# A change to a kernel

A Trainium2 kernel in Tile. Each change is traced through the code before it is run; then its result is given, and at the end why.

## The inputs

From the reference program:

~~~python
D_MODEL = 1024
BATCH = 1
SEQ = 256
DEPTH = 1
HEAD_DIM = 64
N_HEADS = 4
BRANCH_W = N_HEADS * HEAD_DIM
N_BRANCH = 4
Q_BLOCK = 128
CMP_BLOCK = 32
SEL_BLOCK = 64
SEL_TOPK = 16
NSA_WINDOW = 512
SWA_WINDOW = 128
SWA_KV_HEADS = 2
RET_CHUNK = 128
RMS_EPS = 1e-6
LN_EPS = 1e-5
NEG_INF = -1e30
TINY = 1e-30
FORCED_SCORE = 1e4
IN_WIDTHS = (
    BRANCH_W, 6 * HEAD_DIM, 3 * N_HEADS, BRANCH_W,
    BRANCH_W, SWA_KV_HEADS * HEAD_DIM, SWA_KV_HEADS * HEAD_DIM, BRANCH_W,
    BRANCH_W, BRANCH_W, BRANCH_W, BRANCH_W,
    BRANCH_W, BRANCH_W, BRANCH_W, BRANCH_W,
)
IN_W = sum(IN_WIDTHS)
IN_OFFSETS = tuple(int(v) for v in np.cumsum(IN_WIDTHS)[:-1])
DEPTH_2 = 2
N_A_LAYERS = DEPTH_2 // 2
N_B_LAYERS = DEPTH_2 - N_A_LAYERS
CONV_WIDTH = 31
DIFF_HEADS = 8
DIFF_HEAD_DIM = 64
DIFF_V_DIM = 2 * DIFF_HEAD_DIM
ROT_DIM = DIFF_HEAD_DIM // 4
ROPE_THETA = 500000.0
MEM_TOKENS = 256
MEM_HEADS = 4
MEM_HEAD_DIM = D_MODEL // MEM_HEADS
SUBLN_EPS = 1e-5
def setup_inputs(seed=0):
    out = dict(first_inputs(seed))
    for name, value in second_inputs(seed + 1).items():
        if name != "x":
            out[name + "_2"] = value
    return out
def setup_inputs(seed=0):
    import zlib
    import numpy as np
    out = dict(_drawn_inputs(seed))
    spreads = {}
    factors = {'b_ada': 3.063,
     'norm_g': 3.098,
     'cmp_pos': 8.0,
     'sink': 8.0,
     'norm_mix_2': 3.468,
     'norm_mem_2': 8.0,
     'norm_ffn_2': 3.117,
     'norm_final_2': 2.963,
     'conv_b_pw1_2': 5.93,
     'conv_ln_g_2': 2.907,
     'conv_ln_b_2': 5.5,
     'conv_b_pw2_2': 3.209,
     'kv_norm_2': 4.857,
     'diff_lambda_k1_2': 4.685,
     'diff_lambda_k2_2': 5.248,
     'diff_subln_g_2': 6.195}
    for name, (base, spread) in spreads.items():
        noise = np.random.default_rng([zlib.crc32(name.encode()), seed]).standard_normal(out[name].shape)
        drawn = base * np.exp(spread * noise) if base else spread * noise
        out[name] = jnp.asarray(drawn.astype(out[name].dtype))
    for name, factor in factors.items():
        out[name] = (out[name] * factor).astype(out[name].dtype)
    return out
~~~

## The kernel

This version passes the check below. Parts that the changes do not touch are left out, as marked.

~~~python
import math
from contextlib import ExitStack
import numpy as np
import concourse.bass as bass
import concourse.tile as tile
from concourse import mybir
F32 = mybir.dt.float32
F32R = mybir.dt.float32r
I32 = mybir.dt.int32
AF = mybir.ActivationFunctionType
ALU = mybir.AluOpType
AX = mybir.AxisListType
PSUM = bass.MemoryType.PSUM
P = 128
D = 1024
S = 256
HID = 2816
UW = 2048
TINY = 1e-30
NEG = -8e30
LAMBDA_INIT = 0.8 - 0.6 * math.exp(-0.3)
A_Q, A_KV, A_G, A_Z = 0, 256, 640, 652
B_Q, B_K, B_V, B_Z = 908, 1164, 1292, 1420
C_Q, C_K, C_V, C_Z = 1676, 1932, 2188, 2444
D_Q, D_K, D_V, D_Z = 2700, 2956, 3212, 3468
def _cols(*spans):
    return np.concatenate([np.arange(a, a + n) for a, n in spans])
def _win_blocks():
    return [
        ("aq", _cols((A_Q, 256)), 8),
        ("akv", _cols((A_KV + 128, 64), (A_KV + 256, 64), (A_KV, 128)), 8),
        ("dv", _cols((D_V, 256), (A_G, 12)), 4),
        ("v", _cols((A_KV + 192, 64), (A_KV + 320, 64), (B_V, 128), (C_V, 256)), 4),
        ("bq", _cols((B_Q, 64), (B_Q + 128, 64), (B_Q + 64, 64), (B_Q + 192, 64)), 8),
        ("bkck0", _cols((B_K, 128), (C_K, 128)), 8),
        ("ck1cq0", _cols((C_K + 128, 128), (C_Q, 128)), 8),
        ("cq1dk0", _cols((C_Q + 128, 128), (D_K, 128)), 8),
        ("dk1dq0", _cols((D_K + 128, 128), (D_Q, 128)), 8),
        ("dq1", _cols((D_Q + 128, 128)), 8),
        ("zab", _cols((A_Z, 256), (B_Z, 256)), 4),
        ("zcd", _cols((C_Z, 256), (D_Z, 256)), 4),
    ]
_START = "mmm" + "am" * 8 + "mm"
_GATE_AT = "dv"
N_EARLY = _START.count("m")
def _units():
    u = []
    def fm(key, mat, n, cols=None):
        for j in range(0, n, 256):
            u.append((f"{key}{j // 256}", mat, cols, 0, 8, j, min(256, n - j)))
    def tm(key, mat, n, cols=None, nw=512):
        for j in range(0, n, nw):
            for k in range(2):
                u.append((f"{key}{j // nw}k{k}", mat, cols, 4 * k, 4, j, min(nw, n - j)))
    mem = []
    for i in range(2):
        mem += [(f"mv{i}_{n}k{k}", f"mem_w_v{i}", None, 4 * k, 4, 512 * n, 512) for n in range(2) for k in range(2)]
        mem += [(f"mk{i}_{j}", f"mem_w_k{i}", None, 0, 8, 256 * j, 256) for j in range(4)]
    ada = [(f"ada{n}k{k}", "w_ada", None, 4 * k, 4, 512 * n, 512) for n in range(6) for k in range(2)]
    for kind in _START:
        u.append(mem.pop(0) if kind == "m" else ada.pop(0))
    for name, cols, kc in _win_blocks():
        if name == _GATE_AT:
            u += ada
        if kc == 8:
            fm(name, "w_in", len(cols), cols)
        else:
            tm(name, "w_in", len(cols), cols)
    todo = [(i, n) for i in range(4) for n in range(2)]
    br = [(f"br{i}_{n}", f"w_br{i}", None, 0, 2, 512 * n, 512) for i, n in todo]
    for k, (i, n) in enumerate(todo):
        u += [(f"mg{i}_{n}k{h}", f"w_merge{i}", None, 4 * h, 4, 512 * n, 512) for h in range(2)]
        if k > 1:
            u.append(br[k - 2])
    u += br[6:]
    tm("wo", "w_out", D)
    for j in range(4):
        u.append((f"pwa{j}", "w_pw1", None, 0, 8, 256 * j, 256))
        u.append((f"pwg{j}", "w_pw1", None, 0, 8, D + 256 * j, 256))
    u += mem
    tm("pwo", "w_pw2", D)
    def mem_ffn(i):
        tm(f"mq{i}_", f"mem_w_q{i}", D)
        tm(f"mo{i}_", f"mem_w_o{i}", D)
        for j in range(HID // 256):
            u.append((f"fg{i}_{j}", f"ffn_w_gate{i}", None, 0, 8, 256 * j, 256))
            u.append((f"fu{i}_{j}", f"ffn_w_up{i}", None, 0, 8, 256 * j, 256))
            u.append((f"fd{i}_{j}", f"ffn_w_down{i}", None, 2 * j, 2, 0, D))
    mem_ffn(0)
    tm("dk", "diff_w_k", D)
    tm("dqs", "diff_w_q", D)
    tm("dvs", "diff_w_v", D)
    tm("dos", "diff_w_o", D)
    mem_ffn(1)
    return u
UNITS = _units()
UIDX = {u[0]: i for i, u in enumerate(UNITS)}
_COLS = [("c", 8), ("b_ada", 24), ("norm_g", 8), ("b_pw1", 16), ("b_dw", 8), ("w_dw", 256),
# ... lines 99 to 101 left out
COFF, NCOL = {}, 0
# ... lines 103 to 105 left out
_ROWS = ["final_g", "norm_final", "b_pw2", "small"]
ROFF = {n: i for i, n in enumerate(_ROWS)}
_TABS = [("ident", 128), ("cau", 256), ("strict", 128), ("cmpb", 64), ("cmpm", 16), ("invf", 8), ("eye32", 32)]
TOFF, NTAB = {}, 0
# ... lines 110 to 112 left out
def _tables():
# ... lines 114 to 129 left out
    tab["eye32"] = 0.5 * np.tile(np.eye(32), (4, 1))
# ... lines 131 to 139 left out
def _fm(v):
    return np.asarray(v).reshape(-1, P).T
def _arrays(inp):
# ... lines 143 to 149 left out
    for i in range(2):
        for n in ("mem_w_q", "mem_w_k", "mem_w_v", "mem_w_o", "ffn_w_gate", "ffn_w_up", "ffn_w_down"):
            mats[f"{n}{i}"] = g[f"{n}_2"][i]
    w = np.zeros((len(UNITS), P, UW), np.float32)
    for i, (_, m, cols, k0, kc, n0, nw) in enumerate(UNITS):
        a = mats[m][k0 * P:(k0 + kc) * P]
# ... lines 156 to 178 left out
    memt = g["mem_2"][0].reshape(2, P, 8, P).transpose(3, 0, 2, 1).reshape(P, UW)
# ... lines 180 to 184 left out
def body(ctx, tc, a, out, dbg=None):
    nc = tc.nc
    dbg = dbg or {}
    V, A, T, SY = nc.vector, nc.scalar, nc.tensor, nc.sync
    cp = ctx.enter_context(tc.tile_pool(name="cp", bufs=1))
    ring = ctx.enter_context(tc.tile_pool(name="ring", bufs=1))
    acts = ctx.enter_context(tc.tile_pool(name="acts", bufs=1))
    sm = ctx.enter_context(tc.tile_pool(name="sm", bufs=3))
    pm = ctx.enter_context(tc.tile_pool(name="pm", bufs=4, space=PSUM))
    pa = ctx.enter_context(tc.tile_pool(name="pa", bufs=4, space=PSUM))
    dr = ctx.enter_context(tc.tile_pool(name="dr", bufs=1, space=bass.MemoryType.DRAM))
    uid = [0]
    def nm(s):
        uid[0] += 1
        return f"{s}_{uid[0]}"
    def tl(pool, tag, w, bufs=1, dt=F32):
        return pool.tile([P, w], dt, tag=tag, name=nm(tag), bufs=bufs)
    def smt(tag, w, bufs=3):
        return sm.tile([P, w], F32, tag=tag, name=nm(tag), bufs=bufs)
    def mmp():
        return pm.tile([P, 512], F32, tag="mm", name=nm("mm"))
    def atp():
        return pa.tile([P, 512], F32, tag="at", name=nm("at"))
    def dump(name, ap):
        if name in dbg:
            SY.dma_start(dbg[name], ap)
    tabs = cp.tile([P, NTAB], F32, name="tabs")
    cols = cp.tile([P, NCOL], F32, name="cols")
    srow = cp.tile([P, 320], F32, name="srow")
    x = cp.tile([P, 2, D], F32, name="x")
    def tab(n):
        return tabs[:, TOFF[n]:TOFF[n] + dict(_TABS)[n]]
    def col(n, i=0, w=1):
        return cols[:, COFF[n] + i:COFF[n] + i + w]
    ident = tab("ident")
    def bcrow(n):
        t = tl(sm, "bc", D, 2)
        SY.dma_start(t, a["rows"][ROFF[n]:ROFF[n] + 1, :].to_broadcast([P, D]))
        return t
    def raw_unit(key, parts=1):
        i = UIDX[key]
        kc, nw = UNITS[i][4], UNITS[i][6]
        t = tl(ring, "raw", UW, 3)
        step = kc * nw // parts
        for s in range(0, kc * nw, step):
            SY.dma_start(t[:, s:s + step], a["w"][i, :, s:s + step])
            if first:
                first.pop(0)()
        return t, kc, nw
    def split_into(hi, lo, src):
        A.copy(hi, src)
        V.tensor_tensor(lo, src, hi.bitcast(F32), ALU.subtract)
    first = []
    def unit(key, parts=1):
        t, kc, nw = raw_unit(key, parts)
        r = []
        step = D if kc == 8 or kc * nw == D else kc * nw // 2
        for s in range(0, kc * nw, step):
            hi, lo = tl(ring, "whi", D, 5, F32R), tl(ring, "wlo", D, 5, F32R)
            for s2 in range(0, step, 512):
                e2 = min(step, s2 + 512)
                split_into(hi[:, s2:e2], lo[:, s2:e2], t[:, s + s2:s + e2])
            r.append(tuple(z[:, :step].rearrange("p (k n) -> p k n", n=P if kc == 8 else nw) for z in (hi, lo)))
        return r
    def fmv(t):
        return t.rearrange("p (b k t) -> p b k t", b=2, k=8)
    def new_act():
        return fmv(tl(acts, "act", UW, 4, F32R)), fmv(tl(acts, "act", UW, 4, F32R))
    def to_fm(o, act, w):
        (xh, xl), (wh, wl) = act, w
        for k in range(8):
            for i, (w_, x_) in enumerate(((wh, xh), (wh, xl), (wl, xh))):
                T.matmul(o, w_[:, k, :], x_[:, :, k, :], start=k == 0 and i == 0, stop=k == 7 and i == 2)
    def to_tm(o, act, b, ws, nsl=slice(None)):
        xh, xl = act
        tot = sum(w[0].shape[1] for w in ws)
        k = 0
        for wh, wl in ws:
            for kk in range(wh.shape[1]):
                for i, (x_, w_) in enumerate(((xh, wh), (xl, wh), (xh, wl))):
                    T.matmul(o, x_[:, b, k, :], w_[:, kk, nsl], start=k == 0 and i == 0, stop=k == tot - 1 and i == 2)
                k += 1
    def tm_phase(key, act, fin, nb=2):
        for n in range(nb):
            ws = unit(f"{key}{n}k0") + unit(f"{key}{n}k1")
            nw = ws[0][0].shape[2]
            for b in range(2):
                p = mmp()
                to_tm(p[:, :nw], act, b, ws)
                fin(b, n, p)
    MAGIC = 0x5F3759DF - (1 << 22) - (1 << 31)
    def rsqrt(hv, n):
        y = smt(f"rsy{n}", n)
        t = smt(f"rst{n}", n)
        V.tensor_scalar(t.bitcast(I32), hv.bitcast(I32), 1, None, ALU.logical_shift_right)
        V.tensor_scalar(y.bitcast(I32), t.bitcast(I32), -1, MAGIC, ALU.mult, ALU.add)
        for i in range(3):
            if n == 1:
                V.scalar_tensor_tensor(t, y, hv, y, ALU.mult, ALU.mult)
            else:
                V.tensor_tensor(t, y, y, ALU.mult)
                V.tensor_tensor(t, t, hv, ALU.mult)
            y2 = smt(f"rsy{n}", n) if i < 2 else smt(f"rsr{n}", n, 6)
            V.scalar_tensor_tensor(y2, t, 1.5, y, ALU.subtract, ALU.mult)
            y = y2
        return y
    def transposes(srcs):
        p = atp()
        for c, s in enumerate(srcs):
            T.transpose(p[:, c * P:(c + 1) * P], s, ident)
        return p[:, :len(srcs) * P]
    def k_t(p):
        return p.rearrange("p (k t) -> p k t", t=P)
    def chunks(src, c0, n=4):
        return [src[:, (c0 + c) * P:(c0 + c + 1) * P] for c in range(n)]
    class Prep:
        def __init__(self, *gains):
            self.gains, self.acts, self.hv, self.r = gains, None, {}, [None, None]
        def part(self, b, n, stat=True):
            if self.acts is None:
                self.acts = [new_act() for _ in self.gains]
            xb = x[:, b, n * 512:n * 512 + 512]
            p = transposes(chunks(xb, 0))
            for (hi, lo), g in zip(self.acts, self.gains):
                for i in range(4):
                    c, sl = 4 * n + i, slice(i * P, i * P + P)
                    A.activation(hi[:, b, c, :], p[:, sl], AF.Copy, scale=g[:, c:c + 1])
                    V.scalar_tensor_tensor(lo[:, b, c, :], p[:, sl], g[:, c:c + 1], hi[:, b, c, :].bitcast(F32), ALU.mult, ALU.subtract)
            if stat:
                self.stat(b, n)
        def stat(self, b, n, eps=1e-6):
            ss, hv = smt("ss", 1), smt("hv", 1)
            A.activation(tl(sm, "junk", 512, 1), x[:, b, n * 512:n * 512 + 512], AF.Square, accum_out=ss)
            if n == 0:
                V.tensor_scalar(hv, ss, 0.5 / D, 0.5 * eps, ALU.mult, ALU.add)
                self.hv[b] = hv
            else:
                V.scalar_tensor_tensor(hv, ss, 0.5 / D, self.hv[b], ALU.mult, ALU.add)
                self.r[b] = rsqrt(hv, 1)
    def x_stat(b):
        q = Prep()
        q.stat(b, 0)
        q.stat(b, 1)
        return q.r[b]
    def over_partitions(r):
        t = tl(sm, "rbc", 256, 2)
        A.copy(t, transposes([z.to_broadcast([P, P]) for z in r]))
        return t
    def transposed(pool, pieces, bufs=3):
        r = []
        for s in range(0, len(pieces), 4):
            part = pieces[s:s + 4]
            p = transposes(part)
            t = tl(pool, "pt", 512, bufs)
            (A.copy if (s // 4) % 2 == 0 else V.tensor_copy)(t[:, :P * len(part)], p)
            r += chunks(t, 0, len(part))
        return r
    def fin_x(nxt, scale=0.5):
        def fin(b, n, p):
            nsl = slice(n * 512, n * 512 + 512)
            V.scalar_tensor_tensor(x[:, b, nsl], p, scale if isinstance(scale, float) else scale[b], x[:, b, nsl], ALU.mult, ALU.add)
            if nxt is not None:
                nxt.part(b, n)
        return fin
    X_AT = 8
    FMAX = -3.0e38
    kvd = [[dr.tile([P, UW], F32, name=f"kvd{i}{j}") for j in range(2)] for i in range(2)]
    rope = cp.tile([P, 2, 2, 8], F32, name="rope")
    lam = cp.tile([P, 1], F32, name="lam")
    subg = cp.tile([P, 1], F32, name="subg")
    gq = cp.tile([P, 8], F32, name="gq")
    early = ctx.enter_context(ExitStack())
    pz = early.enter_context(tc.tile_pool(name="pz", bufs=1))
    with tc.tile_pool(name="p0", bufs=1) as p0:
        memt = tl(p0, "memt", UW)
        mact = new_act()
        def mem_part(b, h):
            def load():
                o = b * D + 512 * h
                SY.dma_start(memt[:, o:o + 512], a["memt"][:, o:o + 512])
                sl = slice(4 * h, 4 * h + 4)
                split_into(mact[0][:, b, sl], mact[1][:, b, sl], fmv(memt)[:, b, sl])
            return load
        spills, late = [], []
        def mem_units():
            for i in range(2):
                vv = tl(p0, "kst", UW) if i else tl(pz, "mgd", UW)
                vvv = vv.rearrange("p (b n) -> p b n", b=2)
                for n in range(2):
                    ws = unit(f"mv{i}_{n}k0", 1 if i + n else 2)
                    yield
                    ws += unit(f"mv{i}_{n}k1", 1 if i + n else 2)
                    for b in range(2):
                        p = mmp()
                        to_tm(p, mact, b, ws)
                        A.copy(vvv[:, b, n * 512:n * 512 + 512], p)
                    if n == 1:
                        (spills.append if i == 0 else late.append)((kvd[i][1], vv))
                    yield
                for j in range(4):
                    u = unit(f"mk{i}_{j}")
                    if j % 2 == 0:
                        kT = tl(pz, "tm", D, 3)
                    p = mmp()
                    for jj in range(2):
                        to_fm(p[:, jj * 256:jj * 256 + 256], mact, u[jj])
                    o = j % 2 * 512
                    V.tensor_copy(kT[:, o:o + 512], p)
                    spills.append((kvd[i][0][:, 512 * j:512 * j + 512], kT[:, o:o + 512]))
                    yield
        mem_part(0, 0)()
        first += [mem_part(1, 0), mem_part(0, 1), mem_part(1, 1)]
        mem = mem_units()
        n0 = _START.index("a")
        for _ in range(n0):
            next(mem)
        SY.dma_start(cols, a["cols"])
        ct = smt("ct", 8)
        A.activation(ct, col("c", 0, 8), AF.Tanh, scale=0.5)
        V.scalar_tensor_tensor(ct, ct, 1.0, col("c", 0, 8), ALU.add, ALU.mult)
        csil = cp.tile([P, 8], F32, name="csil")
        V.tensor_copy(csil, ct)
        mod = cp.tile([P, 24], F32, name="mod")
        xT = tl(p0, "xT", UW)
        xTv = fmv(xT)
        pada = [None]
        def ada_unit(n, k2):
            t = raw_unit(f"ada{n}k{k2}")[0].rearrange("p (k n) -> p k n", k=4)
            if k2 == 0:
                pada[0] = atp()
# ... lines 415 to 417 left out
            if k2 == 1:
                rowt = tl(sm, "xs", 512, 3)
                A.copy(rowt, pada[0])
                p = transposes(chunks(rowt, 0))
                m4 = smt("m4", 4)
                V.tensor_reduce(m4, p.rearrange("p (c g i) -> p c g i", c=4, g=4)[:, :, :, 0], AX.X, ALU.add)
                V.scalar_tensor_tensor(mod[:, 4 * n:4 * n + 4], m4, 0.5, col("b_ada", 4 * n, 4), ALU.mult, ALU.add)
        def x_rows():
            for b in range(2):
                xs = tl(p0, "xn", D, 2)
                V.tensor_scalar(xs, x[:, b, :], x_stat(b), None, ALU.mult)
                for c0 in (0, 4):
                    A.copy(xTv[:, b, c0:c0 + 4, :], k_t(transposes(chunks(xs, c0))))
        def h_rows():
            gs = cp.tile([P, 8], F32, name="gs")
            V.scalar_tensor_tensor(gs, mod[:, 8:16], 1.0, col("norm_g", 0, 8), ALU.add, ALU.mult)
            for c in range(8):
                V.tensor_scalar(xTv[:, :, c, :], xTv[:, :, c, :], gs[:, c:c + 1], mod[:, c:c + 1], ALU.mult, ALU.add)
                if c % 2:
                    sl = slice(c - 1, c + 1)
                    for b in range(2):
                        split_into(hact[0][:, b, sl, :], hact[1][:, b, sl, :], xTv[:, b, sl, :])
        hact = new_act()
        ia = 0
        for i, kind in enumerate(_START[n0:]):
            if i == 1:
                SY.dma_start(tabs, a["tabs"])
            if i == X_AT:
                SY.dma_start(x.rearrange("p b n -> p (b n)"), a["x"])
                x_rows()
            if kind == "m":
                next(mem)
                continue
            ada_unit(ia // 2, ia % 2)
            ia += 1
            if ia == 8:
                h_rows()
        for o, i in late:
            SY.dma_start(o, i)
        dump("mod", mod)
        dump("h", xT)
        SY.dma_start(srow, a["rows"][ROFF["small"]:ROFF["small"] + 1, 0:320].to_broadcast([P, 320]))
        posi = cp.tile([P, 2], I32, name="posi")
        SY.dma_start(posi, a["posn"])
        posf = cp.tile([P, 2], F32, name="posf")
        V.tensor_copy(posf, posi)
        ang, turns = smt("ang", 16), smt("turns", 16)
        for b in range(2):
            V.tensor_scalar(ang[:, b * 8:b * 8 + 8], tab("invf"), posf[:, b:b + 1], None, ALU.mult)
        BIGC = float(1.5 * 2 ** 23)
        V.tensor_scalar(turns, ang, float(1.0 / (2 * math.pi)), BIGC, ALU.mult, ALU.add)
        V.tensor_scalar(turns, turns, BIGC, None, ALU.subtract)
        rest, left = 2 * math.pi, ang
        for bits in (7, 7, 7, None):
            if bits is None:
                c = float(np.float32(rest))
            else:
                q = 2.0 ** (math.floor(math.log2(rest)) - bits)
                c = math.floor(rest / q) * q
# ... lines 477 to 497 left out
    with tc.tile_pool(name="p1", bufs=1) as p1:
        nsat = tl(sm, "bc", D, 2)
        SY.dma_start(nsat, a["bias"][:, :D])
        nsab = nsat.rearrange("p (h k) -> p h k", h=4)
        f2 = lambda: tl(p1, "f2", 512, 5).rearrange("p (c t) -> p c t", c=2)
        qk = {}
        vt = p1.tile([P, 2, 512], F32, name="vt")
        dvt = p1.tile([P, 2, 268], F32, name="dvt")
        def fm_unit(key):
            p = mmp()
            for j, w in enumerate(unit(key + "0")):
                to_fm(p[:, j * 256:j * 256 + 256], hact, w)
            return p
        p = fm_unit("aq")
        qk["aq"] = f2()
        A.copy(qk["aq"].rearrange("p c t -> p (c t)"), p)
        p = fm_unit("akv")
        kw = qk["akw"] = f2()
        A.copy(kw[0:64, 0, :], p[0:64, 0:256])
        V.tensor_copy(kw[64:128, 1, :], p[64:128, 0:256])
        A.copy(kw[64:128, 0, :], p[0:64, 0:256])
        V.tensor_copy(kw[0:64, 1, :], p[64:128, 0:256])
        ac = tl(p1, "t2", 512, 5).rearrange("p (j c) -> p j c", c=16)
        V.memset(ac, 0.0)
        for hf in (slice(0, 64), slice(64, 128)):
            o = hf.start // 8
            V.tensor_tensor(ac[hf, :, o:o + 8].rearrange("p j c -> p c j"), p[hf, 256:512].rearrange("p (c j) -> p c j", c=8),
# ... lines 525 to 528 left out
        V.tensor_scalar(gq, mod[:, 16:24], 0.25, None, ALU.mult)
        tm_phase("dv", hact, lambda b, n, p: A.copy(dvt[:, b, :], p[:, :268]), 1)
        tm_phase("v", hact, lambda b, n, p: A.copy(vt[:, b, :], p), 1)
        p = atp()
        for i in range(4):
            w1 = tl(sm, "xs", 512, 3)
            SY.dma_start(w1, a["w1"][:, i * 512:i * 512 + 512])
            for j in range(8):
                T.matmul(p[:16, :64], ac[:, 8 * i + j, :], w1[:, j * 64:j * 64 + 64], start=i + j == 0, stop=i == 3 and j == 7)
        csa = tl(p1, "t2", 512, 5)
        csa, ct = csa[:, :64], csa[:, 64:128]
# ... lines 540 to 543 left out
        cs = p1.tile([P, 4, 32], F32, name="cs")
# ... lines 545 to 549 left out
        kc = p1.tile([P, 8], F32, name="kc")
# ... lines 551 to 553 left out
        vcbd = p1.tile([P, 256], F32, name="vcbd")
# ... lines 555 to 562 left out
        def fin_z(i):
            def fin(b, n, p):
                z = p1.tile([P, 512], F32, name=nm("z"))
                zt = tl(p1, "t2", 512, 5)
                A.activation(zt, p, AF.Tanh, scale=0.5)
                V.scalar_tensor_tensor(z, zt, 1.0, p, ALU.add, ALU.mult)
                sz[i][b], sz[i + 1][b] = z[:, :256], z[:, 256:]
            return fin
        tm_phase("zab", hact, fin_z(0), 1)
        tm_phase("zcd", hact, fin_z(2), 1)
        tg = p1.tile([P, 2, 12], F32, name="tg")
        A.activation(tg, dvt[:, :, 256:268], AF.Tanh, scale=0.5)
        yh, yl = (tl(acts, "act", UW, 4, F32R).rearrange("p (i b k t) -> p i b k t", i=4, b=2, k=2) for _ in range(2))
        def finish_branch(i, b, o, sc):
            y = tl(p1, "y", 256, 2)
            V.scalar_tensor_tensor(y, o, sc, sz[i][b], ALU.mult, ALU.mult)
            dump(f"y{i}{b}", y)
            split_into(yh[:, i, b], yl[:, i, b], k_t(transposes(chunks(y, 0, 2))))
        def t2():
            return tl(p1, "t2", 512, 5)
        def half(i):
            return slice(64 * i, 64 * i + 64)
        def nsa(b):
            nk = P * (b + 1)
            qs = slice(b * P, b * P + P)
            m, nmx, den = smt("m", 12), smt("nmx", 12), smt("den", 12)
            e = []
            pc = [atp(), atp()]
            for h in range(4):
                T.matmul(pc[h % 2][:, (h // 2) * 8:(h // 2) * 8 + 8], qk["aq"][half(h % 2), h // 2, qs], kc[half(h % 2), :])
            scv = smt("sc_", 32).rearrange("p (h j) -> p h j", h=4)
            cb = tab("cmpb").rearrange("p (b h j) -> p b h j", b=2, h=4)
            for hh in range(2):
                V.tensor_tensor(scv[:, hh::2, :], pc[hh][:, :16].rearrange("p (h j) -> p h j", h=2), cb[:, b, hh::2, :], ALU.add)
            mc = smt("mc", 4)
            V.tensor_reduce(mc, scv, AX.X, ALU.max)
            V.tensor_tensor(scv, scv, mc[:, :, None].to_broadcast([P, 4, 8]), ALU.subtract)
            ec = tl(p1, "ec", 128, 2)
            V.memset(ec, 0.0)
            ecv = ec.rearrange("p (h j) -> p h j", h=4)[:, :, 0:8]
            A.activation(ecv, scv, AF.Exp, scale=0.125)
            V.tensor_tensor(ecv, ecv, tab("cmpm").rearrange("p (b j) -> p b j", b=2)[:, b, None, :].to_broadcast([P, 4, 8]), ALU.mult)
            denv = den.rearrange("p (h r) -> p h r", h=4)
            V.tensor_reduce(denv[:, :, 0], ecv, AX.X, ALU.add)
            for h in range(4):
                p = atp()
                pv = p[:, :2 * nk].rearrange("p (r k) -> p r k", r=2)
                T.matmul(pv, qk["aq"][half(h % 2), h // 2, qs], kw[half(h % 2), :, :nk])
                sv = t2()[:, :2 * nk].rearrange("p (r k) -> p r k", r=2)
                for r in range(2):
                    V.tensor_tensor_reduce(out=sv[:, r], in0=pv[:, r], in1=nsab[:, h, 256 - nk:], scale=1.0, scalar=FMAX,
                                           op0=ALU.add, op1=ALU.max, accum_out=m[:, 3 * h + 1 + r:3 * h + 2 + r])
                V.tensor_scalar(nmx[:, 3 * h + 1:3 * h + 3], m[:, 3 * h + 1:3 * h + 3], -0.125, None, ALU.mult)
                for r in range(2):
                    i = 3 * h + 1 + r
                    A.activation(sv[:, r], sv[:, r], AF.Exp, bias=nmx[:, i:i + 1], scale=0.125, accum_out=den[:, i:i + 1])
                e.append(sv)
            rd, gsc = smt("rd", 12), smt("gsc", 12)
            V.tensor_scalar(rd, den, TINY, None, ALU.max)
            V.reciprocal(rd, rd)
            V.scalar_tensor_tensor(gsc, tg[:, b], 1.0, rd, ALU.add, ALU.mult)
            gv = gsc.rearrange("p (h r) -> p h r", h=4)
            V.tensor_tensor(ecv, ecv, gv[:, :, 0:1].to_broadcast([P, 4, 8]), ALU.mult)
            pct = tl(p1, "pct", P, 2)
            A.copy(pct, transposes([ec]))
            o = atp()
            T.matmul(o[:, :256], pct, vcbd, start=True, stop=False, skip_group_check=True)
            for h in range(4):
                for r in range(2):
                    i = 3 * h + 1 + r
                    V.tensor_scalar(e[h][:, r], e[h][:, r], gsc[:, i:i + 1], None, ALU.mult)
            todo = [(h, r, kb) for h in range(4) for r in range(2) for kb in range(b + 1)]
            pts = transposed(p1, [e[h][:, r, kb * P:(kb + 1) * P] for h, r, kb in todo])
            for n, ((h, r, kb), pt) in enumerate(zip(todo, pts)):
                T.matmul(o[:, half(h)], pt, vt[:, kb, half(r)], start=False, stop=n == len(todo) - 1, skip_group_check=True)
            finish_branch(0, b, o[:, :256], 0.5)
        def scores(qn, kn, b, half_of, chunk_of, kchunk_of):
            nk = P * (b + 1)
            ps, n, r = [atp(), atp()], [0, 0], []
            for h in range(4):
                hf = half_of(h)
                o = ps[hf][:, n[hf] * 256:n[hf] * 256 + nk]
                n[hf] += 1
                T.matmul(o, qk[qn][half(hf), chunk_of(h), b * P:b * P + P], qk[kn][half(hf), kchunk_of(h), :nk])
                r.append(o)
            return r
        def weigh(b, av, col_of):
            todo = [(h, kb) for h in range(4) for kb in range(b + 1)]
            pts = transposed(p1, [av[h][:, kb * P:(kb + 1) * P] for h, kb in todo])
            o = atp()
            for (h, kb), pt in zip(todo, pts):
                c = col_of(h)
                T.matmul(o[:, half(h)], pt, vt[:, kb, c:c + 64], start=kb == 0, stop=kb == b)
            return o[:, :256]
        def h_d(t):
            return t.rearrange("p (h d) -> p h d", d=64)
        def swa(b):
# ... lines 660 to 663 left out
            for h in range(4):
                s = t2()[:, :nk]
                V.tensor_tensor_reduce(out=s, in0=ps[h], in1=swab[:, h, 256 - nk:], scale=1.0, scalar=FMAX, op0=ALU.add,
                                       op1=ALU.max, accum_out=m[:, h:h + 1])
                e.append(s)
            V.scalar_tensor_tensor(m[:, 4:8], m[:, 0:4], 0.125, srow[:, 0:4], ALU.mult, ALU.max)
            V.tensor_scalar(nmx[:, 0:4], m[:, 4:8], -1.0, None, ALU.mult)
# ... lines 671 to 681 left out
        def stick(b):
# ... lines 683 to 685 left out
            for h in range(4):
# ... lines 687 to 697 left out
                V.scalar_tensor_tensor(t[:, 256:256 + nk], t[:, :nk], 1.0, sf[:, 1:nk + 1], ALU.add, ALU.mult)
                av.append(t[:, 256:256 + nk])
            finish_branch(2, b, weigh(b, av, lambda h: 256 + 64 * h), 0.5)
        def retention():
            dect = tl(sm, "bc", D, 2)
            SY.dma_start(dect, a["dec"])
            decv = dect.rearrange("p (h q) -> p h q", h=4)
            sd = {}
# ... lines 706 to 720 left out
                    for kb in range(b + 1):
                        q0 = (b - kb) * P
                        T.matmul(o[:, half(h)], sd[h, kb][:, q0:q0 + P], dvt[:, kb, half(h)], start=kb == 0, stop=kb == b)
                pv = h_d(o[:, :256])
                mu = smt("mu", 4)
                V.tensor_reduce(mu, pv, AX.X, ALU.add)
                V.tensor_scalar(mu, mu, 1.0 / 64, None, ALU.mult)
                xc = tl(p1, "ov", 256, 2)
                xv = h_d(xc)
                V.tensor_tensor(xv, pv, mu[:, :, None].to_broadcast([P, 4, 64]), ALU.subtract)
                sq = t2()[:, :256]
                A.activation(sq, xc, AF.Square)
                hv = smt("hv4", 4)
                V.tensor_reduce(hv, h_d(sq), AX.X, ALU.add)
                V.tensor_scalar(hv, hv, 0.5 / 64, 0.5e-5, ALU.mult, ALU.add)
                rs = rsqrt(hv, 4)
                V.tensor_tensor(xv, xv, rs[:, :, None].to_broadcast([P, 4, 64]), ALU.mult)
                finish_branch(3, b, xc, 1.0)
        for o, i in spills:
            SY.dma_start(o, i)
        nsa(1)
        nsa(0)
        swat = tl(sm, "bc", D, 2)
        SY.dma_start(swat, a["bias"][:, D:])
        swab = swat.rearrange("p (h k) -> p h k", h=4)
        def fm_pair(key, n0, c0, n1=None, c1=None):
            p = fm_unit(key)
            for n, c, j, cpy in ((n0, c0, 0, A.copy), (n1, c1, 1, V.tensor_copy)):
                if n:
                    if n not in qk:
                        qk[n] = f2()
                    cpy(qk[n][:, c, :], p[:, 256 * j:256 * j + 256])
        fm_pair("bq", "bq", 0, "bq", 1)
        fm_pair("bkck0", "bk", 0, "ck", 0)
        swa(1)
        swa(0)
        fm_pair("ck1cq0", "ck", 1, "cq", 0)
# ... lines 758 to 762 left out
        retention()
        mgd = tl(pz, "mgd", UW).rearrange("p (b n) -> p b n", b=2)
        tms = {}
        def merge_gate(i, n):
            ws = unit(f"mg{i}_{n}k0") + unit(f"mg{i}_{n}k1")
            tv = tms[i, n] = tl(pz, "tm", D, 3).rearrange("p (b n) -> p b n", b=2)
            for b in range(2):
                p = mmp()
                to_tm(p, hact, b, ws)
                A.activation(tv[:, b], p, AF.Tanh, scale=0.5)
        def project(i, n):
            w = unit(f"br{i}_{n}")
            nsl = slice(n * 512, n * 512 + 512)
            tv = tms.pop((i, n))
            for b in range(2):
                p = mmp()
                to_tm(p, (yh[:, i], yl[:, i]), b, w)
                if i == 0:
                    V.scalar_tensor_tensor(mgd[:, b, nsl], tv[:, b], 1.0, p, ALU.add, ALU.mult)
                else:
                    t = t2()
                    V.scalar_tensor_tensor(t, tv[:, b], 1.0, p, ALU.add, ALU.mult)
                    V.tensor_tensor(mgd[:, b, nsl], mgd[:, b, nsl], t, ALU.add)
        todo = [(i, n) for i in range(4) for n in range(2)]
        for k, (i, n) in enumerate(todo):
# ... lines 788 to 791 left out
        def merged(n):
            if gact[0] is None:
                gact[0] = new_act()
            for b in range(2):
                p = k_t(transposes(chunks(mgd[:, b, :], 4 * n)))
                split_into(gact[0][0][:, b, 4 * n:4 * n + 4, :], gact[0][1][:, b, 4 * n:4 * n + 4, :], p)
        project(*todo[6])
        merged(0)
        project(*todo[7])
        merged(1)
        dump("mgd", mgd)
        gateb = tl(pz, "tm", D, 3)
        for c0 in (0, 4):
            A.copy(gateb[:, c0 * P:(c0 + 4) * P], transposes([gq[:, c0 + c:c0 + c + 1].to_broadcast([P, P]) for c in range(4)]))
        def fin_out(b, n, p):
            nsl = slice(n * 512, n * 512 + 512)
            t = t2()
            V.tensor_tensor(t, p, gateb[:, nsl], ALU.mult)
            V.tensor_tensor(x[:, b, nsl], x[:, b, nsl], t, ALU.add)
            nxt.part(b, n)
        fgm = cp.tile([P, 8], F32, name="fgm")
# ... lines 813 to 818 left out
    rr = []
    for b in range(2):
        r1 = nxt.r[b]
        V.scalar_tensor_tensor(x[:, b, :], x[:, b, :], r1, fg, ALU.mult, ALU.mult)
        dump("x1", x)
        r = smt("r12", 1)
        V.tensor_tensor(r, r1, x_stat(b), ALU.mult)
        rr.append(r)
    rbc = over_partitions(rr)
    for b in range(2):
        V.tensor_tensor(x[:, b, :], x[:, b, :], bp, ALU.add)
    with tc.tile_pool(name="p2", bufs=1) as p2:
        bgh = p2.tile([P, 8], F32, name="bgh")
        V.tensor_scalar(bgh, col("b_pw1", 8, 8), 0.5, None, ALU.mult)
        us = [p2.tile([P, 2, 288], F32, name=f"u{i}") for i in range(2)]
        for u in us:
            V.memset(u[:, :, 0:30], 0.0)
            V.memset(u[:, :, 286:288], 0.0)
        memt = tl(p2, "memt", UW)
        SY.dma_start(memt, a["memt"])
        cacc = p2.tile([P, 8, 256], F32, name="cacc")
        eye32 = tab("eye32")[:, None, :].to_broadcast([P, 32, 32])
        for j in range(4):
            ua, ug = unit(f"pwa{j}"), unit(f"pwg{j}")
            for jj in range(2):
                c = 2 * j + jj
                p = mmp()
                to_fm(p[:, 0:256], hact, ua[jj])
                to_fm(p[:, 256:512], hact, ug[jj])
                t = tl(p2, "glu", 512, 2)
                V.tensor_tensor(t.rearrange("p (i t) -> p i t", i=2), p.rearrange("p (i t) -> p i t", i=2),
                                rbc[:, None, :].to_broadcast([P, 2, 256]), ALU.mult)
                A.activation(t[:, :256], t[:, :256], AF.Identity, bias=col("b_pw1", c))
                A.activation(t[:, 256:], t[:, 256:], AF.Tanh, bias=bgh[:, c:c + 1], scale=0.5)
                u = us[j % 2]
                V.scalar_tensor_tensor(u[:, jj, 30:286], t[:, 256:], 1.0, t[:, :256], ALU.add, ALU.mult)
            rep = p2.tile([P, 2, 4, 284], F32, tag="rep", name=nm("rep"), bufs=2)
            cuts = ((0, 2),) if j < 3 else ((0, 1), (1, 2))
            for c0, c1 in cuts:
                for s in range(4):
                    for g in range(4):
                        o, i = rep[32 * s:32 * s + 32, c0:c1, g], u[32 * g:32 * g + 32, c0:c1, s:s + 284]
                        if (s + g) % 4 == 3:
                            A.copy(o, i)
                        else:
                            V.tensor_copy(o, i)
            p = atp()
            for jj in range(2):
                c = 2 * j + jj
                wd = p2.tile([P, 8, 4, 32], F32, tag="wd", name=nm("wd"), bufs=2)
                V.tensor_tensor(wd.rearrange("p t g j -> p (t g) j"), eye32,
                                col("w_dw", 32 * c, 32)[:, :, None].to_broadcast([P, 32, 32]), ALU.mult)
                for t_ in range(8):
                    for g in range(4):
                        T.matmul(p[32 * g:32 * g + 32, 256 * jj:256 * jj + 256], wd[:, t_, g, :],
                                 rep[:, jj, g, 4 * t_:4 * t_ + 256], start=t_ == 0, stop=t_ == 7, skip_group_check=True,
                                 tile_position=(0, 32 * g))
                A.activation(cacc[:, c, :], p[:, 256 * jj:256 * jj + 256], AF.Identity, bias=col("b_dw", c))
        dump("cacc", cacc)
        lbh, lgh = smt("lbh", 8), smt("lgh", 8)
        V.tensor_scalar(lgh, col("ln_g", 0, 8), 0.5, None, ALU.mult)
        V.tensor_scalar(lbh, col("ln_b", 0, 8), 0.5, None, ALU.mult)
        sact = new_act()
        for b in range(2):
            pt = [transposes([cacc[:, c, b * P:b * P + P] for c in range(c0, c0 + 4)]) for c0 in (0, 4)]
            st, mv, hv, nb = smt("st", 12), smt("mv", 2), smt("hv", 1), smt("nb", 1)
            for i in range(2):
                V.bn_stats(st[:, 6 * i:6 * i + 6], pt[i])
            V.bn_aggr(mv, st)
            V.tensor_scalar(hv, mv[:, 1:2], 0.5, 0.5e-5, ALU.mult, ALU.add)
            rs = rsqrt(hv, 1)
            V.scalar_tensor_tensor(nb, mv[:, 0:1], -1.0, rs, ALU.mult, ALU.mult)
            v = tl(p2, "lnv", D, 2)
            for i in range(2):
                A.activation(v[:, i * 512:i * 512 + 512], pt[i], AF.Identity, bias=nb, scale=rs)
            for c0 in (0, 4):
                p = transposes(chunks(v, c0))
                t, z = tl(p2, "lnt", 512, 2), tl(p2, "lnz", 512, 2)
                for i in range(4):
                    c, sl = c0 + i, slice(i * P, i * P + P)
                    A.activation(t[:, sl], p[:, sl], AF.Tanh, bias=lbh[:, c:c + 1], scale=lgh[:, c:c + 1])
                    V.tensor_scalar(z[:, sl], p[:, sl], col("ln_g", c), col("ln_b", c), ALU.mult, ALU.add)
                V.scalar_tensor_tensor(z, t, 1.0, z, ALU.add, ALU.mult)
                split_into(sact[0][:, b, c0:c0 + 4, :], sact[1][:, b, c0:c0 + 4, :], k_t(z))
        for j in range(N_EARLY - 12, 4):
            w = raw_unit(f"mk1_{j}")[0].rearrange("p (j k n) -> p j k n", j=2, k=8)
            p = mmp()
            for jj in range(2):
                for k in range(8):
                    T.matmul(p[:, jj * 256:jj * 256 + 256], w[:, jj, k, :], fmv(memt)[:, :, k, :], start=k == 0, stop=k == 7)
            kT = tl(p2, "glu", 512, 2)
            V.tensor_copy(kT, p)
            SY.dma_start(kvd[1][0][:, 512 * j:512 * j + 512], kT)
        nxt = Prep(col("norm_mem0", 0, 8))
        tm_phase("pwo", sact, fin_x(nxt))
    dump("x2", x)
    def mem_attention(i, prep):
        with tc.tile_pool(name=f"pm{i}", bufs=1) as pp:
            kTt, vvt = tl(pp, "kT", UW), tl(pp, "vv", UW)
            SY.dma_start(kTt, kvd[i][0])
            SY.dma_start(vvt, kvd[i][1])
            kT = kTt.rearrange("p (c m) -> p c m", c=8)
            vv = vvt.rearrange("p (b n) -> p b n", b=2)
            hact, r = prep.acts[0], prep.r
            oact = []
            def heads(b, n, pq):
                if not oact:
                    oact.append(new_act())
                qt, qT, e = tl(pp, "qt", 512, 3), tl(pp, "qT", 512, 3), tl(pp, "e", 512, 3)
                A.activation(qt, pq, AF.Copy, scale=r[b])
                V.tensor_copy(qT, transposes(chunks(qt, 0)))
                nx, den, rd = smt("nx", 2), smt("den2", 2), smt("rd2", 2)
                p = atp()
                for h in range(2):
                    for c in range(2):
                        cc = 2 * h + c
                        T.matmul(p[:, h * 256:h * 256 + 256], qT[:, cc * P:cc * P + P], kT[:, 4 * n + cc, :], start=c == 0, stop=c == 1)
                V.tensor_reduce(nx, p.rearrange("p (h m) -> p h m", h=2), AX.X, ALU.max, negate=True)
                V.tensor_scalar(nx, nx, 0.0625, None, ALU.mult)
                for h in range(2):
                    hs = slice(h * 256, h * 256 + 256)
                    A.activation(e[:, hs], p[:, hs], AF.Exp, bias=nx[:, h:h + 1], scale=0.0625, accum_out=den[:, h:h + 1])
                V.reciprocal(rd, den)
                for h in range(2):
                    hs = slice(h * 256, h * 256 + 256)
                    V.tensor_scalar(e[:, hs], e[:, hs], rd[:, h:h + 1], None, ALU.mult)
                pts = transposed(pp, chunks(e, 0))
                p = atp()
                for c in range(4):
                    cc = 4 * n + c
                    for kb in range(2):
                        T.matmul(p[:, c * P:c * P + P], vv[:, kb, cc * P:cc * P + P], pts[2 * (c // 2) + kb], start=kb == 0, stop=kb == 1)
                split_into(oact[0][0][:, b, 4 * n:4 * n + 4, :], oact[0][1][:, b, 4 * n:4 * n + 4, :], k_t(p))
            tm_phase(f"mq{i}_", hact, heads)
            nxt = Prep(col(f"norm_ffn{i}", 0, 8))
            tm_phase(f"mo{i}_", oact[0], fin_x(nxt, 1.0))
        return nxt
    def ffn(i, prep, nxt):
        with tc.tile_pool(name=f"pf{i}", bufs=1) as pp:
# ... lines 958 to 960 left out
            for b in range(2):
                rh.append(smt("rh", 1))
                V.tensor_scalar(rh[b], r[b], 0.5, None, ALU.mult)
            acc = [[mmp(), mmp()] for _ in range(2)]
            nj = HID // 256
            def down(j, ud, hh, hl, blocks=(0, 1)):
                for b in blocks:
                    bs = slice(b * P, b * P + P)
                    for jj in range(2):
                        wh, wl = ud[jj]
                        for n in range(2):
                            nsl = slice(n * 512, n * 512 + 512)
                            for q, (h_, w_) in enumerate(((hh, wh), (hl, wh), (hh, wl))):
                                T.matmul(acc[b][n], h_[:, jj, bs], w_[:, 0, nsl], start=j + jj + q == 0,
                                         stop=j == nj - 1 and jj == 1 and q == 2)
            prev = None
            for j in range(nj):
                ug, uu = unit(f"fg{i}_{j}"), unit(f"fu{i}_{j}")
                hh, hl = (tl(pp, n, 512, 2, F32R).rearrange("p (c t) -> p c t", c=2) for n in ("hidh", "hidl"))
                for jj in range(2):
                    p = atp()
                    to_fm(p[:, 0:256], hact, ug[jj])
                    to_fm(p[:, 256:512], hact, uu[jj])
                    t, f = tl(pp, "ft", 256, 2), tl(pp, "ff", 256, 2)
                    V.tensor_tensor(f, p[:, 0:256], rbc, ALU.mult)
                    A.activation(t, f, AF.Tanh, scale=0.5)
                    V.scalar_tensor_tensor(f, t, 1.0, f, ALU.add, ALU.mult)
                    V.tensor_tensor(f, f, p[:, 256:512], ALU.mult)
                    split_into(hh[:, jj, :], hl[:, jj, :], f)
                if prev is not None and j < nj - 1:
                    down(*prev)
                    prev = None
                pend = ([prev] if prev else []) + [(j, unit(f"fd{i}_{j}"), hh, hl)]
                prev = pend[-1]
            for b in range(2):
# ... lines 996 to 999 left out
    def rotate(pool, t, b):
        tv = t.rearrange("p (g d) -> p g d", g=8)
        a1, a2 = tv[:, :, 0:8], tv[:, :, 8:16]
        cs_ = rope[:, 0, b, None, :].to_broadcast([P, 8, 8])
        sn_ = rope[:, 1, b, None, :].to_broadcast([P, 8, 8])
        w = [tl(pool, f"ro{k}", 64, 2).rearrange("p (g d) -> p g d", g=8) for k in range(4)]
        V.tensor_tensor(w[0], a1, cs_, ALU.mult)
        V.tensor_tensor(w[1], a2, sn_, ALU.mult)
        V.tensor_tensor(w[2], a1, sn_, ALU.mult)
        V.tensor_tensor(w[3], a2, cs_, ALU.mult)
        V.tensor_tensor(a1, w[0], w[1], ALU.subtract)
        V.tensor_tensor(a2, w[2], w[3], ALU.add)
    def diff_attention(prep, nxt):
        with tc.tile_pool(name="pd", bufs=1) as pp:
# ... lines 1014 to 1017 left out
            def side(dst, key, act, then):
                def fin(b, n, p):
                    t = tl(pp, "qt", 512, 4)
                    A.activation(t, p, AF.Copy, scale=r[b])
                    rotate(pp, t, b)
                    A.copy(dst[:, 4 * n:4 * n + 4, b * P:b * P + P], k_t(transposes(chunks(t, 0))))
                    if then is not None:
                        for h2 in (2 * n, 2 * n + 1):
                            pend[b, h2] = then(b, h2)
                tm_phase(key, act, fin)
# ... lines 1028 to 1090 left out
            def fin_v(b, n, p):
                A.activation(vs[:, b, n * 512:n * 512 + 512], p, AF.Copy, scale=r[b])
                outputs(b, n)
# ... lines 1094 to 1115 left out
def build(arrays, dbg=None):
    import concourse.bacc as bacc
    nc = bacc.Bacc("TRN2", target_bir_lowering=False, num_devices=1)
    a = {k: nc.dram_tensor(f"in_{k}", v.shape, mybir.dt.from_np(v.dtype), kind="ExternalInput").ap() for k, v in arrays.items()}
    out = nc.dram_tensor("out_0_dram", (1, S, D), F32, kind="ExternalOutput").ap()
    d = None
    if dbg:
        d = {k: nc.dram_tensor("dbg_" + k, s, F32, kind="ExternalOutput").ap() for k, s in dbg.items() if k != "stop"}
        d["stop"] = dbg.get("stop")
    with tile.TileContext(nc) as tc, ExitStack() as ctx:
        body(ctx, tc, a, out, d)
    return nc
def kernel(**inputs):
    from concourse.bass_utils import run_bass_kernel_spmd
    arrays = _arrays(inputs)
    nc = build(arrays)
    r = run_bass_kernel_spmd(nc, [{f"in_{k}": v for k, v in arrays.items()}], core_ids=[0])
    return r.results[0]["out_0_dram"]
~~~

## The check

Each version is built for the chip and then run in the instruction-level simulator with its race detector on. The run must end, and the outputs must be finite and agree with the reference within bounds. A version can fail by a data race, a semaphore race, a deadlock, NaN or inf, wrong values, a read of memory that it has not written, or a refusal by the build. The simulator fills memory that was never written with NaN and refuses most reads of bytes that still belong to an earlier tile. Tile gives a tile its slot at its first write; tiles of one tag take their slots in the order in which the code first writes them, while other ready work may be reordered; a deadlock over slots is found when the kernel is built.

## Change 1, to the kernel above

~~~diff
--- before.py
+++ after.py
@@ -40,9 +40,8 @@
         ("zab", _cols((A_Z, 256), (B_Z, 256)), 4),
         ("zcd", _cols((C_Z, 256), (D_Z, 256)), 4),
     ]
-_START = "mmm" + "am" * 8 + "mm"
+_START = "mmm" + "am" * 8 + "m"
 _GATE_AT = "dv"
-N_EARLY = _START.count("m")
 def _units():
     u = []
     def fm(key, mat, n, cols=None):
@@ -52,10 +51,11 @@
         for j in range(0, n, nw):
             for k in range(2):
                 u.append((f"{key}{j // nw}k{k}", mat, cols, 4 * k, 4, j, min(nw, n - j)))
-    mem = []
+    mv, mk = ([], []), ([], [])
     for i in range(2):
-        mem += [(f"mv{i}_{n}k{k}", f"mem_w_v{i}", None, 4 * k, 4, 512 * n, 512) for n in range(2) for k in range(2)]
-        mem += [(f"mk{i}_{j}", f"mem_w_k{i}", None, 0, 8, 256 * j, 256) for j in range(4)]
+        mv[i].extend((f"mv{i}_{n}k{k}", f"mem_w_v{i}", None, 4 * k, 4, 512 * n, 512) for n in range(2) for k in range(2))
+        mk[i].extend((f"mk{i}_{j}", f"mem_w_k{i}", None, 0, 8, 256 * j, 256) for j in range(4))
+    mem = mv[0] + mk[0] + mk[1] + mv[1]
     ada = [(f"ada{n}k{k}", "w_ada", None, 4 * k, 4, 512 * n, 512) for n in range(6) for k in range(2)]
     for kind in _START:
         u.append(mem.pop(0) if kind == "m" else ada.pop(0))
@@ -365,32 +365,35 @@
                 sl = slice(4 * h, 4 * h + 4)
                 split_into(mact[0][:, b, sl], mact[1][:, b, sl], fmv(memt)[:, b, sl])
             return load
-        spills, late = [], []
+        soon, late = [], []
         def mem_units():
-            for i in range(2):
-                vv = tl(p0, "kst", UW) if i else tl(pz, "mgd", UW)
-                vvv = vv.rearrange("p (b n) -> p b n", b=2)
-                for n in range(2):
-                    ws = unit(f"mv{i}_{n}k0", 1 if i + n else 2)
-                    yield
-                    ws += unit(f"mv{i}_{n}k1", 1 if i + n else 2)
-                    for b in range(2):
-                        p = mmp()
-                        to_tm(p, mact, b, ws)
-                        A.copy(vvv[:, b, n * 512:n * 512 + 512], p)
-                    if n == 1:
-                        (spills.append if i == 0 else late.append)((kvd[i][1], vv))
-                    yield
-                for j in range(4):
-                    u = unit(f"mk{i}_{j}")
-                    if j % 2 == 0:
-                        kT = tl(pz, "tm", D, 3)
+            vv = tl(pz, "mgd", UW)
+            vvv = vv.rearrange("p (b n) -> p b n", b=2)
+            for n in range(2):
+                ws = unit(f"mv0_{n}k0", 1 if n else 2)
+                yield
+                ws += unit(f"mv0_{n}k1", 1 if n else 2)
+                for b in range(2):
                     p = mmp()
-                    for jj in range(2):
-                        to_fm(p[:, jj * 256:jj * 256 + 256], mact, u[jj])
-                    o = j % 2 * 512
-                    V.tensor_copy(kT[:, o:o + 512], p)
-                    spills.append((kvd[i][0][:, 512 * j:512 * j + 512], kT[:, o:o + 512]))
+                    to_tm(p, mact, b, ws)
+                    A.copy(vvv[:, b, n * 512:n * 512 + 512], p)
+                yield
+            late.append((kvd[0][1], vv))
+            for q in range(4):
+                kT = tl(pz, "tm", D, 3) if q else tl(p0, "kst", D)
+                for jj in range(2):
+                    u = unit(f"mk{q // 2}_{2 * (q % 2) + jj}")
+                    p = mmp()
+                    for j in range(2):
+                        to_fm(p[:, j * 256:j * 256 + 256], mact, u[j])
+                    V.tensor_copy(kT[:, 512 * jj:512 * jj + 512], p)
+                    if q > 1 and jj == 0:
+                        for o, i in soon:
+                            SY.dma_start(o, i)
+                        soon.clear()
+                    if jj == 1:
+                        o = D * (q % 2)
+                        (late if q else soon).append((kvd[q // 2][0][:, o:o + D], kT))
                     yield
         mem_part(0, 0)()
         first += [mem_part(1, 0), mem_part(0, 1), mem_part(1, 1)]
@@ -452,8 +455,6 @@
             ia += 1
             if ia == 8:
                 h_rows()
-        for o, i in late:
-            SY.dma_start(o, i)
         dump("mod", mod)
         dump("h", xT)
         SY.dma_start(srow, a["rows"][ROFF["small"]:ROFF["small"] + 1, 0:320].to_broadcast([P, 320]))
@@ -736,7 +737,7 @@
                 rs = rsqrt(hv, 4)
                 V.tensor_tensor(xv, xv, rs[:, :, None].to_broadcast([P, 4, 64]), ALU.mult)
                 finish_branch(3, b, xc, 1.0)
-        for o, i in spills:
+        for o, i in late:
             SY.dma_start(o, i)
         nsa(1)
         nsa(0)
@@ -834,8 +835,6 @@
         for u in us:
             V.memset(u[:, :, 0:30], 0.0)
             V.memset(u[:, :, 286:288], 0.0)
-        memt = tl(p2, "memt", UW)
-        SY.dma_start(memt, a["memt"])
         cacc = p2.tile([P, 8, 256], F32, name="cacc")
         eye32 = tab("eye32")[:, None, :].to_broadcast([P, 32, 32])
         for j in range(4):
@@ -875,6 +874,13 @@
                                  tile_position=(0, 32 * g))
                 A.activation(cacc[:, c, :], p[:, 256 * jj:256 * jj + 256], AF.Identity, bias=col("b_dw", c))
         dump("cacc", cacc)
+        mact = new_act()
+        for b in range(2):
+            for h in range(2):
+                m = tl(p2, "glu", 512, 2)
+                SY.dma_start(m, a["memt"][:, D * b + 512 * h:D * b + 512 * h + 512])
+                sl = slice(4 * h, 4 * h + 4)
+                split_into(mact[0][:, b, sl], mact[1][:, b, sl], k_t(m))
         lbh, lgh = smt("lbh", 8), smt("lgh", 8)
         V.tensor_scalar(lgh, col("ln_g", 0, 8), 0.5, None, ALU.mult)
         V.tensor_scalar(lbh, col("ln_b", 0, 8), 0.5, None, ALU.mult)
@@ -900,15 +906,14 @@
                     V.tensor_scalar(z[:, sl], p[:, sl], col("ln_g", c), col("ln_b", c), ALU.mult, ALU.add)
                 V.scalar_tensor_tensor(z, t, 1.0, z, ALU.add, ALU.mult)
                 split_into(sact[0][:, b, c0:c0 + 4, :], sact[1][:, b, c0:c0 + 4, :], k_t(z))
-        for j in range(N_EARLY - 12, 4):
-            w = raw_unit(f"mk1_{j}")[0].rearrange("p (j k n) -> p j k n", j=2, k=8)
-            p = mmp()
-            for jj in range(2):
-                for k in range(8):
-                    T.matmul(p[:, jj * 256:jj * 256 + 256], w[:, jj, k, :], fmv(memt)[:, :, k, :], start=k == 0, stop=k == 7)
-            kT = tl(p2, "glu", 512, 2)
-            V.tensor_copy(kT, p)
-            SY.dma_start(kvd[1][0][:, 512 * j:512 * j + 512], kT)
+        for n in range(2):
+            ws = unit(f"mv1_{n}k0") + unit(f"mv1_{n}k1")
+            for b in range(2):
+                p = mmp()
+                to_tm(p, mact, b, ws)
+                v = tl(p2, "glu", 512, 2)
+                A.copy(v, p)
+                SY.dma_start(kvd[1][1][:, D * b + 512 * n:D * b + 512 * n + 512], v)
         nxt = Prep(col("norm_mem0", 0, 8))
         tm_phase("pwo", sact, fin_x(nxt))
     dump("x2", x)
~~~

### Trace

1. Hunks in order.
- `_START` loses one "m"; `N_EARLY` is removed.
- `_units`: the `mem` order becomes mv0, mk0, mk1, mv1.
- `mem_units`: rewritten. Lists `soon` and `late`; tags "mgd" and "tm" in `pz`, "kst" in `p0` now width D; DRAM tiles `kvd`.
- The end of `p0`: the `late` loop is removed.
- Before `nsa(1)`: the `spills` loop becomes the `late` loop.
- `p2`: the `memt` tile and its DMA are removed.
- After `dump("cacc", ...)`: a new pair of "act" tiles, four "glu" tiles, four loads and four splits.
- Before `pwo`: the mk1 loop becomes an mv1 loop, using ring slots, "mm" PSUM, "glu" and DMAs to `kvd[1][1]`.

2. Count of generator steps. `_START` has 3 + 8 + 1 = 12 "m". `n0 = _START.index("a")` is 3, so three `next(mem)` run first and nine run in the loop. The generator yields twice per n (4) and once per (q, jj) (8), since the kept `yield` sits at the depth of the `for jj` body. That makes 12. The twelfth call runs q=3, jj=1, and `late.append` comes before its yield, so no call raises StopIteration and no work is left unexecuted.

3. The loop over `_START[n0:]` now has 17 entries, with "a" at 0, 2, ..., 14. `X_AT = 8` is still reached, and `ia == 8` occurs at i=14, so `h_rows()` still runs. In `_units`, 12 pops take mv0, mk0 and mk1; `u += mem` appends the four mv1 units. Loads go through `UIDX[key]`, so order alone cannot select the wrong weights. All shown uses of `N_EARLY` are gone. Part of `_arrays` is left out, and no verdict is drawn from it.

4. Are the memory activations complete before their first matmul? `first` holds three loaders. `unit("mv0_0k0", 2)` pops two and `mv0_0k1` (also parts 2) pops the third. Matmuls start only after that, because `to_tm(p, mact, b, ws)` follows the second unit. `mem_part(0, 0)()` ran directly, so all four quarters are written.

5. Key indices. For q=0, jj=0 the key is mk0_0; q=1, jj=1 gives mk0_3; q=2, jj=0 gives mk1_0; q=3, jj=1 gives mk1_3. The half goes to `kT[:, 512 * jj:512 * jj + 512]` and the tile to columns `D * (q % 2)`. Unit number j = 2(q%2)+jj therefore lands at 1024(q%2)+512jj = 512j, the old position `512 * j`. The inner `j` is rebound only in `for j in range(2)`, after the key has been formed. The loop `for o, i in soon` rebinds `o`, but `o = D * (q % 2)` resets it before use.

6. Is every piece stored? q=0 goes to `soon`, sent at q=2, jj=0 and cleared. At q=3, jj=0 the list is empty. `late` holds `vv` for `kvd[0][1]`, q=1 for `kvd[0][0][:, D:]`, and q=2, q=3 for both halves of `kvd[1][0]`. They are sent before `nsa(1)`. `kvd[1][1]` is left to `p2`. No DRAM column that `mem_attention` loads is missing provided the p2 part fills all 2048 columns (step 9).

7. Slots in `pz` and `p0`. "tm" has 3 buffers and q=1, 2, 3 take exactly three. The next "tm" writer is `merge_gate`, after the `late` DMAs in the code. Its tanh waits for those reads, which depend only on finished copies. "mgd" has one buffer: `vv` is read by a `late` DMA, and the merged tile is written in `project`, later. Could "kst" be reused by `p1` memory while its DMA reads it? The Tile release depends on all accessors, the DMA included, so the next owner waits.

8. "act" has 4 slots. Around the end of `p1` the live pairs are `gact` and the Prep pair that `hact` names in the convolution; the lines binding that name are partly left out. The wo matmuls finish with `gact`, so the new `mact` pair takes those two slots. `sact`'s first write follows all `to_fm(p[:, 0:256], hact, ...)` reads, so that pair is free. `Prep(col("norm_mem0", 0, 8))` first writes inside the pwo `fin_x`; by code order the last mv1 `to_tm` read of `mact` precedes it and needs nothing from it. Then `oact` takes sact's pair. Is there a cycle in the middle? `mact` waits on wo matmuls, `sact` on the pw matmuls, the Prep pair on mv1 matmuls: each waits backwards only.

9. The loads: `a["memt"][:, D * b + 512 * h: ...]`. The host array is transposed to (d, b, k, t), so that slice is b, k=4h..4h+3. `k_t(m)` is [P, 4, 128] and `mact[0][:, b, sl]` is [P, 4, 128]; they agree. The stores cover b in 0,1 and n in 0,1 at `D * b + 512 * n`, 512 wide: 0, 1024, 512, 1536. All 2048 columns are filled, in the (b n) order that `vvt.rearrange("p (b n) -> ...", b=2)` reads.

10. "glu" has 2 buffers: eight `t` tiles, four `m`, four `v`. m0 and m1 wait for the last `t` tiles, read by the `scalar_tensor_tensor` into `u`; m2 waits for m0's splits, which need `mact`'s slots, already free by step 8. v0 waits for the m2 splits, v2 for v0's store. On the sync queue the m loads follow every pwa/pwg load, and the v0 and v1 stores precede the mv1_1 loads in code, so no wait points at a load queued behind it. A load hoisted by the scheduler changes only slot timing, with weights needing ring slots freed by n=0 matmuls that depend on no store.

11. Ring. Each mv1 unit has kc·nw = 2048 and step 1024, so two pairs; four pairs are live against 5 slots. The chunk shape [P, 2, 512] gives `tot` = 8, matching eight k of `mact`. The start flag is set on k=0, i=0 alone, and each group owns its own "mm" bank, so no second open group clears its bits. The Trainium skill says a first flag clears the bits of the whole bank; here that is the group's own.

12. Operands. `A.copy(v, p)` reads fp32 PSUM into SBUF and the DMA reads SBUF, so PSUM is not touched by DMA. The split writes F32R from SBUF, as in `mem_part`. A DMA-load-then-engine-read edge exists for each `m`, and Tile places the wait.

13. Name capture. `mact` is rebound in `body` and `mem_units`/`mem_part` close over it; the generator has made its last step and `first` is empty, so no closure sees the new tiles. `memt` in `p0` is still bound for `mem_part`. The shown functions bind their own `m`, `h`, `n`, `v`, `ws`.

14. Space: p2 loses an 8 KiB tile, "kst" halves, and nothing grows. Precision: mk1_1..3 move from plain fp32 matmuls to the three-term split that mk1_0 used already, and mv1 keeps that split.

15. Nothing found leads to failure. The riskiest new access is the write of the second `mact` pair into the 4-slot "act" tag. It closes because `mact = new_act()` follows the wo phase and precedes `sact`, and because the mv1 `to_tm` reads precede the pwo Prep writes. The forecast is that this version builds, ends and agrees with the reference.

Verdict before the run: it passes the check (chance of passing: 90 in 100).

### Result

The version passed the check.

## Why change 1 passed

A near version produced NaN or inf:

~~~text
NonfiniteError: kvd10_81 has 131072 nan elements, 50%
~~~

From that version to this one:

~~~diff
--- before.py
+++ after.py
@@ -392,7 +392,8 @@
                             SY.dma_start(o, i)
                         soon.clear()
+                    if jj == 1:
+                        o = D * (q % 2)
+                        (late if q else soon).append((kvd[q // 2][0][:, o:o + D], kT))
                     yield
-                o = D * (q % 2)
-                (late if q else soon).append((kvd[q // 2][0][:, o:o + D], kT))
         mem_part(0, 0)()
         first += [mem_part(1, 0), mem_part(0, 1), mem_part(1, 1)]
~~~

The place most easily broken is the last append in `mem_units()`. `_START` now holds 12 "m", so `next(mem)` runs 12 times. The generator yields 4 times for mv0 and 8 times over q and jj, 12 in all. It therefore stops for good at the `yield` of q=3, jj=1. Any statement after that yield never runs.

In this version, `if jj == 1:` with its append stands before that `yield`. The q=3 pair, the upper half of `kvd[1][0]` and its `kT`, therefore enters `late`, and `for o, i in late:` stores it before `nsa(1)`.

The near version had the append after the jj loop. For q=0, 1 and 2 the next `next(mem)` ran it; for q=3 nothing did, so `kvd[1][0][:, 1024:2048]` was never stored. The message fits: `kvd10` has 128 × 2048 = 262144 elements, and the unwritten half is 131072, 50%. The check states that the simulator fills unwritten memory with NaN, and `SY.dma_start(kTt, kvd[i][0])` reads the whole tile.

The deciding rule, that code after the last yield a generator reaches does not run, is Python's; the counts come from the code.

On a chip. No chip run of this version is shown, and a pass in the simulator leaves that open.

The trace in hindsight. Step 2 decided it: it counts 12 calls against 12 yields and notes that `late.append` "comes before its yield", exactly the order that the near version lacked. Steps 6 and 9 then account for every column of `kvd`. The recounts hold: 17 entries in `_START[n0:]`, four mv1 units left, four pairs against 5 slots, `tot` = 8, mk1_1 to mk1_3 formerly plain fp32. Step 8 rests partly on left-out lines, those that bind `nxt`, `hact` and the wo phase. The pass settles the doubts over "act" slots, "glu" slots and space as far as the build and the simulator test them.

To carry over. When a change moves statements in a generator that is driven by a fixed number of `next` calls, count calls against yields and check that every append or store meant for the last item stands before the last yield reached.
